# A change to a kernel

A Trainium2 kernel in raw Bass. Each change is traced through the code before it is run; then its result is given, and at the end why.

## The inputs

From the reference program:

~~~python
D_MODEL = 1024
BATCH = 1
SEQ = 128
DEPTH = 2
DEC_BATCH = 1
DEC_SEQ = 256
PAST_LEN = 128
GRID_W = 64
N_HEADS = 8
N_KV_HEADS = 4
HEAD_DIM = 64
KV_GROUP = N_HEADS // N_KV_HEADS
ROPE_THETA = 10000.0
Q_BLOCK = 128
ATTN_Q_W = N_HEADS * HEAD_DIM
ATTN_KV_W = N_KV_HEADS * HEAD_DIM
GMLP_GROUPS = 4
GMLP_CHUNK = 128
GMLP_GROUP_W = 128
GMLP_W = GMLP_GROUPS * GMLP_GROUP_W
DN_HEADS = 4
DN_DK = 128
DN_DV = 128
DN_W = DN_HEADS * DN_DV
DN_CHUNK = 64
CONV_K = 5
N_DIR = 2
N_BRANCH = 3
BRANCH_W = 512
IN_SIZES = (ATTN_Q_W, ATTN_KV_W, ATTN_KV_W, GMLP_W, GMLP_W, 3 * DN_W, N_DIR * DN_HEADS, N_DIR * DN_HEADS, DN_W, N_BRANCH * D_MODEL)
IN_W = sum(IN_SIZES)
FFN_DIM = 2816
N_EXPERTS = 8
TOP_K = 2
EXPERT_DIM = 1408
N_MOD = 6
EPS = 1e-6
kernel_name = 'hybrid_diffusion_prefix_trunk_step'
~~~

The reference program's inputs, by name, type and shape:

~~~text
x_prompt: float32 [1, 128, 1024]
x_sample: float32 [1, 256, 1024]
cache_attn_k: float32 [1, 2, 128, 4, 64]
cache_attn_v: float32 [1, 2, 128, 4, 64]
state_delta: float32 [1, 2, 2, 4, 128, 128]
c: float32 [1, 1024]
c_ctx: float32 [1024]
ada_w: float32 [2, 1024, 6144]
ada_b: float32 [2, 6144]
norms: float32 [2, 4, 1024]
w_in: float32 [2, 1024, 7184]
qk_norm: float32 [2, 2, 64]
gmlp_norm: float32 [2, 512]
gmlp_ws: float32 [2, 4, 128, 128]
gmlp_bs: float32 [2, 4, 128]
dn_conv: float32 [2, 5, 1536]
dn_a_log: float32 [2, 2, 4]
dn_dt_bias: float32 [2, 2, 4]
dn_norm: float32 [2, 128]
w_branch: float32 [2, 3, 512, 1024]
w_out: float32 [2, 1024, 1024]
ffn_w_gate: float32 [1, 1024, 2816]
ffn_w_up: float32 [1, 1024, 2816]
ffn_w_down: float32 [1, 2816, 1024]
moe_router: float32 [1, 1024, 8]
moe_w_gate: float32 [1, 8, 1024, 1408]
moe_w_up: float32 [1, 8, 1024, 1408]
moe_w_down: float32 [1, 8, 1408, 1024]
~~~

## The kernel

This version passes the check below. Parts that the changes do not touch are left out, as marked.

~~~python
import math
from contextlib import ExitStack
import numpy as np
import concourse.bass as bass
from concourse import mybir
F32 = mybir.dt.float32
F32R = mybir.dt.float32r
BF16 = mybir.dt.bfloat16
U32 = mybir.dt.uint32
I32 = mybir.dt.int32
ALU = mybir.AluOpType
ACT = mybir.ActivationFunctionType
AX = mybir.AxisListType
P = 128
D = 1024
KT = D // P
DEPTH = 2
CTX, LAT = 128, 256
TOK = CTX + LAT
NT = TOK // P
# ... lines 21 to 25 left out
FFN = 2816
NE, ED = 8, 1408
EPS = 1e-6
TOP_K, SLOTS = 2, P
NI = 1 + (TOP_K * TOK + (NE - 1) * (SLOTS - 1)) // SLOTS + 1
MIN_ITEMS = TOP_K * TOK // SLOTS
FG, FE = FFN // P, ED // P
C_QA, C_KA, C_U, C_V, C_DN, C_BA, C_Z, C_GATE = 0, 512, 1024, 1536, 2048, 3584, 3600, 4112
NSLOT = 4
SLOT = 4096
# ... lines 36 to 59 left out
def constants():
# ... lines 61 to 79 left out
    parts += [i <= j, np.tile(np.arange(P) + 1.0, (P, 1)), np.tile((e[None] < e[:, None]).reshape(1, -1), (P, 1)),
              np.tile(np.arange(NI), (P, 1))]
    return np.ascontiguousarray(np.concatenate([np.asarray(x, np.float32) for x in parts], 1))
NRES = 5 * P + 128 + 2 + 3 + NE
NMASK = 2 * len(LEVELS) * P
NROUTE = 2 * P + NE * NE + NI
NCST = NRES + NMASK + NROUTE
def build(nc, cst_d, x_prompt, x_sample, cache_k, cache_v, state_in, c, c_ctx, ada_w, ada_b, norms, w_in, qk_norm,
# ... lines 88 to 90 left out
    with ctx:
        def sb(name, n, dt=F32):
            return ctx.enter_context(nc.sbuf_tensor(name, [P, n], dt))
# ... lines 94 to 96 left out
        def sb_at(name, n):
            t = sb(name, n)
            place[name] = nc.sbuf_base - 4 * n
            return t
        def upper(name, where, first, n):
            return nc.alloc_sbuf_tensor_at(name, [P, n], F32R, offset=place[where] + 4 * first)
        ring = sb_at("ring", NSLOT * SLOT)
        H = sb_at("hT", KT * TOK)
# ... lines 105 to 111 stand in the diff
        rows = sb("rowsT", 64 + 96 + 24 + 120)
        modv = sb("modv", DEPTH * 96)
        sm = sb("small", 768)
        def v3(ap, a):
            return ap.rearrange("p (a b) -> p a b", a=a)
        hT, xT = v3(H[:, :], KT), v3(RX[:, 0:KT * TOK], KT)
        yT = v3(RX[:, 3072:6144], KT)
        sqT, sqP = v3(GT[:, 0:3072], KT), v3(CV[:, 0:3072], KT)
        gates = v3(GT[:, :], 24)
        pre = v3(GT[:, 0:12 * CROW], 12)
        dsq = v3(GT[:, 12 * CROW:12 * CROW + 8 * COUT], 8)
        cv = v3(CV[:, :], 12)
        vtok = CV[:, 8 * COUT:8 * COUT + 1536].rearrange("p (t h e) -> p t h e", t=NT, h=DNH)
        ktok = KK_[:, :].rearrange("p (t h e) -> p t h e", t=NT, h=DNH)
        oT = OT[:, :].rearrange("p (b k n) -> p b k n", b=3, k=4)
# ... lines 127 to 130 left out
        iota8 = cst[:, 773:773 + NE]
# ... lines 132 to 144 left out
        wsT = OT[:, 3072:3584]
        ggain = OT[:, 3584:4096]
        qkgain = OT[:, 4096:4224]
        asq = v3(OT[:, 0:2304], NT)
        kcache, vcache = GT[:, 8192:8448], GT[:, 8448:8704]
        wsraw = v3(GT[:, 8704:9216], 4)
        gsc = GT[:, 7168:7680]
        rt = [GT[:, 384 * i:384 * (i + 1)].rearrange("p (h a q) -> p h a q", h=12, a=2) for i in range(4)]
# ... lines 153 to 157 left out
        osum = v3(OT[:, 3072:4608], NT)
        zs = v3(CV[:, 0:1536], NT)
        merged = v3(CV[:, 1536:4608], KT)
        btmp = [RX[:, 6144 + 384 * i:6528 + 384 * i] for i in range(3)]
        sgb = v3(RX[:, 6144:6912], 2)
        ringS = upper("ring_split", "ring", 0, NSLOT * SLOT)
        hT_hi = v3(upper("hT_hi", "work", 7168, KT * TOK)[:, :], KT)
        hT_lo = v3(upper("hT_lo", "hT", 0, KT * TOK)[:, :], KT)
        hid_hi = v3(upper("hid_hi", "gates", 0, FG * TOK)[:, :], FG)
# ... lines 167 to 193 stand in the diff
        def small(n):
            off[0] += n
            assert off[0] <= 768
            return sm[:, off[0] - n:off[0]]
        ba = v3(small(48), NT)
        beta, gg, t1, t2, beg, edec, eg = (v3(small(24), NT) for _ in range(7))
        gcs = v3(small(24), NT)
        table = small(NI + 1).bitcast(I32)
        gm = small(48).rearrange("p (t c n) -> p t c n", t=NT, c=2)
        egl = small(48).rearrange("p (t c n) -> p t c n", t=NT, c=2)
        expa, dtb = small(8), small(8)
        ass, amx, anm, ars = small(36), small(24), small(24), small(24)
        vss, oss = small(3), small(12)
        m8, i8, i8f = small(24), small(24), small(24)
        oh0, oh1, comb = (v3(small(24), NT) for _ in range(3))
        baw = OT[:, 4224:4352]
        dngain = sb("dngain", DK)
        rs = sb("rstd", TOK)
        rtw = sb("routerw", KT * NE)
        B = [ctx.enter_context(nc.psum_tensor(f"bank{i}", [P, 512], F32)) for i in range(8)]
        s_slot = [sem(f"slot{i}_full") for i in range(NSLOT)]
# ... lines 215 to 225 stand in the diff
            if PER[name] * layer + n > 0:
                eng.wait_ge(S[name], PER[name] * layer + n)
        def linker(eng, step):
            n = [0]
            def link(ins):
                n[0] += 1
                ins.then_inc(step, 1)
                eng.wait_ge(step, n[0])
# ... lines 234 to 245 left out
        M_GU, M_DN, M_SLOT = 6, 4, 5
# ... lines 247 to 261 left out
        def freed(eng, unit):
# ... lines 263 to 265 left out
            if kind == "ada":
                eng.wait_ge(ada_mm, at[0] + 1)
            elif kind == "w":
                layer, i = at
                if i < 14:
                    wait(eng, "proj_mm", layer, WIN_END[i])
                elif i < 18:
                    wait(eng, "br_mm", layer, 2 * (i - 13))
                else:
                    wait(eng, "wo_mm", layer, 4 * (i - 17))
            elif at[0] < FF_GU:
                eng.wait_ge(gu_u, 2 * (at[0] + 1))
            else:
                eng.wait_ge(down_mm, at[0] - FF_GU + 1)
        FF_LOOP = 4
        def ff_arrived(eng, j, it):
            u = at_ring("ff", j)
            eng.wait_ge(s_slot[slot(u)], full(u) + ((full(u + 2 * FF_LOOP) - full(u)) * it if it is not None else 0))
        def ff_parts(j):
            u = at_ring("ff", j)
            r0, h0 = slot(u) * SLOT, slot(u + 1) * SLOT
            n, parts = (KT * 256, 2) if j < FF_GU else (FG * P, 1)
            return [(ring[:, r0 + g * n:r0 + (g + 1) * n], ringS[:, h0 + g * n:h0 + (g + 1) * n],
# ... lines 289 to 299 stand in the diff
            return ots_full if j % M_SLOT == M_SLOT - 1 else s_slot[slot(U_MOE + j % M_SLOT)]
        def m_full(j, i):
            s = j % M_SLOT
            at_start = 0 if s == M_SLOT - 1 else full(U_MOE + s - NSLOT)
            here = m_dmas(s) + (m_dmas(s + M_SLOT) if j >= M_SLOT else 0)
            return 16 * (m_dmas(s) + m_dmas(s + M_SLOT)) * i + at_start + 16 * here
        block = ctx.enter_context(nc.Block())
        @block.sync
        def _(sp):
            def load(unit, dst, src):
                sp.dma_start(dst, src).then_inc(s_slot[slot(unit)], 16)
            sp.dma_start(cst[:, :], cst_d[:, 0:NRES]).then_inc(cst_in, 16)
            xtok = v3(RX[:, 3072:6144], NT)
            sp.dma_start(xtok[:, 0], x_prompt[0]).then_inc(x_in, 16)
            sp.dma_start(xtok[:, 1:3], x_sample[0].rearrange("(t p) n -> p t n", p=P)).then_inc(x_in, 16)
            for u, (kind, *at) in enumerate(order):
                if u == 1:
                    sp.wait_ge(rows_in, 96)
                if kind == "w" and at[1] == 4:
                    wait(sp, "xn", at[0], 1)
                    wait(sp, "sq", at[0], 1)
                    sp.dma_start(xpark.rearrange("p (k n) -> p k n", k=KT), xT).then_inc(parked, 16)
# ... lines 322 to 339 left out
                elif at[0] < FF_GU:
                    d = ring[:, slot(u) * SLOT:(slot(u) + 1) * SLOT].rearrange("p (g k n) -> p g k n", g=2, k=KT)
# ... lines 342 to 347 left out
            def moe_load(e, j):
                ex = slice(0, 1) if e is None else bass.ds(e, 1)
                if j < M_GU:
                    n = 256 if j < M_GU - 1 else P
                    d = m_place(j)[:, 0:16 * n].rearrange("p (g k n) -> p g k n", g=2, k=KT)
                    for g, w in enumerate((moe_g, moe_u)):
                        src = w[0, ex, :, 256 * j:256 * j + n].rearrange("a (k p) n -> p (a k) n", p=P)
                        sp.dma_start(d[:, g], src).then_inc(m_sem(j), 16)
                else:
                    n0 = 256 * (j - M_GU)
                    src = moe_d[0, ex, :, n0:n0 + 256].rearrange("a (k p) n -> p (a k) n", p=P)
                    sp.dma_start(m_place(j)[:, 0:FE * 256].rearrange("p (k n) -> p k n", k=FE), src).then_inc(m_sem(j), 16)
            for j in range(4):
                freed(sp, U_MOE + j)
                moe_load(None, j)
# ... lines 363 to 381 stand in the diff
                sp.wait_ge(xo_ev, 2 * t + 2)
                dst = y_prompt[0] if t == 0 else y_sample[0, (t - 1) * P:t * P, :]
                sp.dma_start(dst, v3(GT[:, 0:3072], NT)[:, t]).then_inc(y_out, 16)
            sp.wait_ge(y_out, 16 * NT)
        @block.gpsimd
        def _(pool):
# ... lines 388 to 399 left out
            for layer in range(DEPTH):
                wait(pool, "x_new", layer, 0)
                for dst, src in ((v3(baw, KT), w_in[layer, :, C_BA:C_BA + 16].rearrange("(k p) n -> p k n", p=P)),
# ... lines 403 to 407 left out
                    pool.dma_start(dst, src).then_inc(lw_in, 16)
# ... lines 409 to 458 left out
                        pool.wait_ge(st_out, 32 * (layer + 1))
                        for d in range(2):
                            pool.dma_start(state[:, d], state_in[0, layer, d].rearrange("h k e -> k h e")).then_inc(st_in, 16)
                wait(pool, "s_or", layer, 6)
                wait(pool, "s_st", layer, 12)
                wait(pool, "oc_mm", layer, 3)
# ... lines 465 to 470 stand in the diff
        @block.tensor
        def _(pe):
            mm = nc.tensor.matmul
            def tr(out, in_):
                return nc.tensor.transpose(out, in_, ident)
# ... lines 476 to 480 left out
            for i in range(4):
                tr(B[0][:, i * P:(i + 1) * P], st[:, i]).then_inc(rt_mm, 1)
            pe.wait_ge(x_in, 32)
            xtok = v3(RX[:, 3072:6144], NT)
            for t in range(NT):
                for half in range(2):
                    for k in range(4):
                        last = tr(B[2 + 2 * t + half][:, k * P:(k + 1) * P], xtok[:, t, (4 * half + k) * P:(4 * half + k + 1) * P])
# ... lines 489 to 532 left out
            for layer in range(DEPTH):
# ... lines 534 to 562 left out
                for j in range(8):
                    if j >= 2:
                        wait(pe, "droot", layer, j - 1)
                    mm(B[2 + j % 2][:, 0:COUT], ones, dsq[:, j], start=True, stop=True).then_inc(S["dst"], 1)
                token_tiles(layer, T_UV + 3, unit(6))
                wait(pe, "g_ok", layer, 1)
                for t in range(NT):
                    c0 = 32 * t
# ... lines 571 to 616 left out
                def scores(i):
# ... lines 618 to 623 left out
                    mm(B[2 + i % 2][:, 0:P if t == 0 else TOK], q, keys, start=True, stop=True).then_inc(S["at_s"], 1)
# ... lines 625 to 803 left out
                def gate_up(j, it=None):
                    first = 2 * j + (2 * FF_LOOP * it if it is not None else 0)
                    parts = [(v3(hi, KT), v3(lo, KT)) for _, hi, lo in ff_parts(j)]
                    for r in range(2):
                        for g, (done, used) in enumerate(((gu_g, gu_s), (gu_u, gu_h))):
# ... lines 809 to 812 left out
                            hi, lo = parts[g]
                            split_product(B[2 * g + r][:, 0:TOK], lambda k: hi[:, k, r * P:(r + 1) * P],
                                          lambda k: lo[:, k, r * P:(r + 1) * P], hT_hi, hT_lo, KT).then_inc(done, 1)
                if layer == 0:
# ... lines 817 to 824 left out
                    for m in range(8):
# ... lines 826 to 829 left out
                        (_, hi, lo), = ff_parts(j)
                        split_product(B[4 + m % 2][:, 0:TOK], lambda k: v3(hi, FG)[:, k], lambda k: v3(lo, FG)[:, k],
                                      hid_hi, hid_lo, FG).then_inc(down_mm, 1)
                else:
                    pe.wait_ge(ada_cp, 2 * ADA_U)
                    for t in range(NT):
                        for k in range(KT):
                            last = mm(B[6][:, NE * t:NE * (t + 1)], hT[:, k, t * P:(t + 1) * P], v3(rtw[:, :], KT)[:, k],
                                      start=k == 0, stop=k == KT - 1)
                    last.then_inc(rl_mm, 1)
                    for n in range(2 * NT):
                        t, half = divmod(n, 2)
                        for k in range(4):
                            last = tr(B[H_BANK[n]][:, k * P:(k + 1) * P], hT[:, 4 * half + k, t * P:(t + 1) * P])
                        last.then_inc(ht_mm, 1)
                    pe.wait_ge(rl_ok, 1)
                    pe.wait_ge(route_in, 16)
                    for t in range(NT + 1):
                        c0 = 32 + NE * t
                        for a in range(min(t + 1, NT)):
# ... lines 850 to 862 stand in the diff
                        for m in range(KT):
                            pe.wait_ge(sc_ad, KT * i + (m if m else 1))
# ... lines 865 to 903 stand in the diff
            wait(pe, "x_new", DEPTH, 0)
            for t in range(NT):
                for half in range(2):
                    for k in range(4):
                        last = tr(B[2 + 2 * t + half][:, k * P:(k + 1) * P], xT[:, 4 * half + k, t * P:(t + 1) * P])
                    last.then_inc(xo_mm, 1)
        @block.scalar
        def _(act):
            go = nc.scalar.activation
            link = linker(act, act_step)
            def copy(out, in_):
                return go(out, in_, ACT.Copy)
            act.wait_ge(rt_ev, 4)
            go(rows[:, 160:176], rows[:, 160:176], ACT.Silu).then_inc(sc_ok, 1)
            for t in range(NT):
                for half in range(2):
                    act.wait_ge(xt_mm, 2 * t + half + 1)
                    copy(xT[:, 4 * half:4 * half + 4, t * P:(t + 1) * P], v3(B[2 + 2 * t + half][:, :], 4)).then_inc(xt_ev, 1)
            def square(src, dst):
                go(dst, src, ACT.Square).then_inc(S["sq"], 1)
# ... lines 924 to 934 left out
            def ada_copy(n, b, buf):
                act.wait_ge(ada_mm, n + 1)
                copy(ada_rows(n, buf), B[b + n % 2][0:2, :]).then_inc(ada_ev, 1)
            act.wait_ge(xt_ev, 2 * NT)
            for layer in range(DEPTH):
# ... lines 940 to 956 left out
                for j in range(12):
                    wait(act, "proj_mm", layer, j + 1)
                    copy(pre[:, j, 2:2 + CTX], B[j % 2][:, 0:CTX])
                    copy(pre[:, j, CTX + 6:CTX + 6 + LAT], B[j % 2][:, CTX:TOK]).then_inc(S["proj_ev"], 1)
# ... lines 961 to 963 left out
                for t in range(NT):
                    wait(act, "proj_mm", layer, T_A + t + 1)
                    for a in range(2):
                        src = B[(T_A + t) % 2][:, 256 * a:256 * a + 256].rearrange("p (b c d) -> p b c d", b=2, c=2)
                        dst = qkv[:, t, 256 * a:256 * a + 256].rearrange("p (c b d) -> p b c d", b=2, c=2)
# ... lines 969 to 983 left out
                wait(act, "conv", layer, 12)
# ... lines 985 to 988 left out
                go(GT[:, 12 * CROW:12 * CROW + 8 * COUT], CV[:, 0:8 * COUT], ACT.Square).then_inc(S["dsq"], 1)
                for j in range(8):
                    wait(act, "dst", layer, j + 1)
# ... lines 992 to 1007 left out
                for i in range(6):
                    wait(act, "kvt_mm", layer, i + 1)
                    dst = vtok[:, i] if i < 3 else ktok[:, i - 3]
                    copy(dst, v3(B[(5, 6, 7, 2, 3, 4)[i]][:, :], 4)).then_inc(S["kvt_ev"], 1)
                for i in range(6):
                    wait(act, "tr_mm", layer, i + 1)
                    if i < 3:
                        copy(qTt[:, :, i * P:(i + 1) * P], v3(B[2 + i][:, :], 4)).then_inc(S["tr_ev"], 1)
                    elif i < 5:
                        copy(kTt[:, :, 256 * (i - 3):256 * (i - 2)], v3(B[2 + i][:, :], 2)).then_inc(S["tr_ev"], 1)
                    else:
                        copy(wsT, B[7][:, :]).then_inc(S["tr_ev"], 1)
                for t in range(NT):
                    wait(act, "b_t", layer, t + 1)
                    copy(oT[:, 1, :, t * P:(t + 1) * P], v3(B[5 + t][:, :], 4)).then_inc(S["b_ev"], 1)
                n_at = NT * HEADS
                for i in range(n_at + 3):
# ... lines 1025 to 1033 left out
                    if 1 <= i <= n_at:
# ... lines 1035 to 1039 left out
                        copy(PTb[:, j % 2, 0:w], B[4 + j % 2][:, 0:w]).then_inc(S["at_pt"], 1)
                    if i >= 10 and i % 8 == 2:
                        t = i // 8 - 1
                        wait(act, "at_pv", layer, 8 * (t + 1))
                        copy(oT[:, 0, :, t * P:(t + 1) * P], v3(B[6 + t % 2][:, :], 4)).then_inc(S["at_o"], 1)
# ... lines 1045 to 1050 left out
                for pair in range(3):
# ... lines 1052 to 1058 left out
                    for s in range(1, len(LEVELS)):
                        gate()
                        for d in range(2):
                            wait(act, "d_w", layer, 10 * pair + 2 * (s - 1) + d + 1)
                            copy(dn(d, B_W), v3(B[2 + 3 * d][:, :], 4)).then_inc(S["d_we"], 1)
                    for d in range(2):
                        wait(act, "d_uw", layer, 2 * pair + d + 1)
                        copy(dn(d, B_VU), v3(B[2 + 3 * d][:, :], 4))
                        copy(dn(d, B_KW), v3(B[3 + 3 * d][:, :], 4)).then_inc(S["d_uwe"], 1)
# ... lines 1068 to 1072 left out
                go(RX[:, 6144:7680], OT[:, 3072:4608], ACT.Square).then_inc(S["oc_sq"], 1)
# ... lines 1074 to 1076 left out
                go(GT[:, :], GT[:, :], ACT.Sigmoid).then_inc(S["gsig"], 1)
                wait(act, "oc_mm", layer, 3)
                for t in range(NT):
                    copy(oT[:, 2, :, t * P:(t + 1) * P], v3(B[2 + t][:, :], 4)).then_inc(S["oc_ev"], 1)
                ada_copy(at["oc"][0], 6, KK_)
                for m in range(8):
                    wait(act, "wo_mm", layer, m + 1)
                    copy(yT[:, m], B[m % 2][:, 0:TOK]).then_inc(S["wo_ev"], 1)
# ... lines 1085 to 1100 left out
                if layer == 0:
                    def upper_parts(j, it=None):
# ... lines 1103 to 1105 left out
                        for raw, hi, _ in ff_parts(j):
                            copy(hi, raw).then_inc(w_hi, 1)
# ... lines 1108 to 1112 left out
                    copy(hT_hi[:, 0:4], hT[:, 0:4]).then_inc(hs_a, 1)
                    upper_parts(0)
                    unit(0)
                    with act.Fori(0, 2) as it:
                        for j in range(1, 1 + FF_LOOP):
                            unit(j, it)
                    for j in range(1 + 2 * FF_LOOP, FF_GU):
                        unit(j)
                    for m in range(1, 8):
# ... lines 1122 to 1151 stand in the diff
                for n in at["n4"]:
                    ada_copy(n, 6, ada_buf)
            for t in range(NT):
                for half in range(2):
                    act.wait_ge(xo_mm, 2 * t + half + 1)
                    copy(v3(GT[:, 0:3072], NT)[:, t, 512 * half:512 * (half + 1)], B[2 + 2 * t + half][:, :]).then_inc(xo_ev, 1)
        @block.vector
        def _(dve):
# ... lines 1160 to 1169 left out
            for i, (lo, n) in enumerate(((0, 64), (64, 96), (160, 24), (184, 120))):
                dve.wait_ge(rt_mm, 4)
                v.tensor_copy(rows[:, lo:lo + n], B[0][:, i * P:i * P + n]).then_inc(rt_ev, 1)
# ... lines 1173 to 1176 left out
            def ada_take(n, b):
                layer, i = divmod(n, ADA_U)
                dve.wait_ge(ada_t, n + 1)
                dst = mod[:, layer].rearrange("p a k s -> p (a k) s")[:, 4 * i:4 * i + 4]
                v.tensor_tensor(dst, v3(B[b + n % 2][:, 0:8], 4), bc(adab[:, layer, 4 * i:4 * i + 4], 2), ALU.add).then_inc(ada_cp, 1)
# ... lines 1182 to 1210 left out
            for layer in range(DEPTH):
# ... lines 1212 to 1219 left out
                for j in range(12):
# ... lines 1221 to 1227 left out
                    ins.then_inc(S["conv"], 1)
# ... lines 1229 to 1302 left out
                for pair in range(3):
# ... lines 1304 to 1331 left out
                    for step in range(2):
                        for d in range(2):
# ... lines 1334 to 1337 left out
                            v.tensor_tensor(dn(d, B_VN)[r], dn(d, B_VU)[r], v3(B[2 + 3 * d][r, :], 4), ALU.subtract).then_inc(S["s_vn"], 1)
# ... lines 1339 to 1382 left out
                def hidden(idx, r):
                    dve.wait_ge(gu_s, idx + 1)
                    dve.wait_ge(gu_u, idx + 1)
                    hi, lo = (x[:, bass.ds(idx, 1)].rearrange("p a n -> p (a n)") for x in (hid_hi, hid_lo))
                    v.tensor_tensor(hidf[:, r], B[2 + r][:, 0:TOK], sgb[:, r], ALU.mult).then_inc(gu_f, 1)
                    dve.wait_ge(gu_f, idx + 1)
                    v.tensor_copy(hi, hidf[:, r]).then_inc(gu_hi, 1)
                    dve.wait_ge(gu_hi, idx + 1)
                    v.tensor_tensor(lo, hidf[:, r], hi.bitcast(F32), ALU.subtract).then_inc(gu_h, 1)
                def lower_parts(j, it=None):
                    for g, (raw, hi, lo) in enumerate(ff_parts(j)):
                        dve.wait_ge(w_hi, ff_part(j, it, g))
                        v.tensor_tensor(lo, raw, hi.bitcast(F32), ALU.subtract).then_inc(w_lo, 1)
# ... lines 1396 to 1399 left out
                if layer == 0:
                    wait(dve, "h_v", layer, 8)
                    link(v.tensor_copy(hT_hi[:, 4:8], hT[:, 4:8]))
                    v.tensor_tensor(hT_lo[:, 4:8], hT[:, 4:8], hT_hi[:, 4:8].bitcast(F32), ALU.subtract).then_inc(hs_ok, 1)
                    dve.wait_ge(hs_a, 1)
                    v.tensor_tensor(hT_lo[:, 0:4], hT[:, 0:4], hT_hi[:, 0:4].bitcast(F32), ALU.subtract).then_inc(hs_ok, 1)
# ... lines 1406 to 1418 left out
                else:
# ... lines 1420 to 1428 left out
                    v.tensor_tensor(m8[:, 1::8], m8[:, 1::8], m8[:, 0::8], ALU.subtract).then_inc(rl_c, 1)
# ... lines 1430 to 1434 left out
                    for t in range(NT):
                        for j, (oh, pk) in enumerate(((oh0, sel), (oh1, picked))):
                            c0 = 8 * t + j
                            v.tensor_scalar(oh[:, t], iota8, i8f[:, c0:c0 + 1], m8[:, c0:c0 + 1], ALU.is_equal, ALU.mult)
                            last = v.tensor_scalar(pk[:, t], iota8, i8f[:, c0:c0 + 1], None, ALU.is_equal)
# ... lines 1440 to 1442 left out
                    for half in range(2):
                        v.memset(ytok[:, 512 * half:512 * (half + 1)], 0.0).then_inc(yt_ok, 1)
                    v.memset(scatT, 0.0).then_inc(wt_ev, 1)
                    dve.wait_ge(rk_mm, 1)
                    v.tensor_tensor(rank, v3(B[6][:, 32:56], NT), sel, ALU.mult)
                    link(v.tensor_copy(cnt, B[6][:, 56:64]))
                    link(v.tensor_scalar(nit, cnt, 0.0, None, ALU.is_gt))
                    for n in range(1, NT):
                        link(v.scalar_tensor_tensor(nit, cnt, float(SLOTS * n), nit, ALU.is_gt, ALU.add))
                    link(v.tensor_scalar(nit[:, 0:1], nit[:, 0:1], 1.0, None, ALU.max))
                    link(v.tensor_tensor(tri8, before, nit.unsqueeze(1).to_broadcast([P, NE, NE]), ALU.mult))
                    link(v.tensor_reduce(e_lo, tri8, AX.X, ALU.add))
                    link(v.tensor_tensor(e_hi, e_lo, nit, ALU.add))
                    lo, hi = (x.unsqueeze(1).to_broadcast([P, NI, NE]) for x in (e_lo, e_hi))
                    v.tensor_tensor(own, lo, bc(item, NE), ALU.is_le)
                    link(v.tensor_tensor(own2, hi, bc(item, NE), ALU.is_gt))
                    link(v.tensor_tensor(own, own, own2, ALU.mult))
                    link(v.tensor_tensor(own2, own, iota8.unsqueeze(1).to_broadcast([P, NI, NE]), ALU.mult))
                    link(v.tensor_reduce(it_e, own2, AX.X, ALU.add))
                    v.tensor_copy(table[:, 0:NI], it_e)
                    v.tensor_copy(table[:, NI:NI + 1], e_hi[:, NE - 1:NE]).then_inc(tbl_ok, 1)
                    link(v.tensor_tensor(own2, own, lo, ALU.mult))
                    link(v.tensor_reduce(it_lo, own2, AX.X, ALU.add))
                    link(v.tensor_tensor(it_lo, item, it_lo, ALU.subtract))
                    link(v.tensor_scalar(it_lo, it_lo, float(SLOTS), None, ALU.mult))
                    own4 = own.unsqueeze(2).to_broadcast([P, NI, NT, NE])
                    link(v.tensor_tensor(oprod, own4, rank.unsqueeze(1).to_broadcast([P, NI, NT, NE]), ALU.mult))
                    link(v.tensor_reduce(it_rank, oprod, AX.X, ALU.add))
                    v.tensor_tensor(it_rank, it_rank, bc(it_lo, NT), ALU.subtract)
                    link(v.tensor_tensor(oprod, own4, comb.unsqueeze(1).to_broadcast([P, NI, NT, NE]), ALU.mult))
                    link(v.tensor_reduce(it_comb, oprod, AX.X, ALU.add))
                    def of_item(x, i):
                        ap = x[:, bass.ds(i, 1)].rearrange("p a t -> p (a t)")
                        return ap.unsqueeze(2).to_broadcast([P, NT, SLOTS])
                    def choose(i):
                        v.tensor_tensor(esel, slot1.unsqueeze(1).to_broadcast([P, NT, SLOTS]), of_item(it_rank, i),
                                        ALU.is_equal).then_inc(sel_ok, 1)
                    def add_up(i):
                        dve.wait_ge(sc_ad, KT * i + 1)
# ... lines 1482 to 1502 stand in the diff
                for n in at["n4"]:
                    ada_take(n, 6)
_INS = ["x_prompt", "x_sample", "cache_attn_k", "cache_attn_v", "state_delta", "c", "c_ctx", "ada_w", "ada_b", "norms", "w_in",
        "qk_norm", "gmlp_norm", "gmlp_ws", "gmlp_bs", "dn_conv", "dn_a_log", "dn_dt_bias", "dn_norm", "w_branch", "w_out",
        "ffn_w_gate", "ffn_w_up", "ffn_w_down", "moe_router", "moe_w_gate", "moe_w_up", "moe_w_down"]
_OUTS = [(1, CTX, D), (1, LAT, D), (1, DEPTH, CTX, KVH, HD), (1, DEPTH, CTX, KVH, HD), (1, DEPTH, 2, DNH, DK, DK)]
def kernel(**inputs):
# ... lines 1510 to 1523 left out
    return tuple(r.results[0][f"out_{i}"] for i in range(len(_OUTS)))
~~~

## The check

Each version is built for the chip and then run in the instruction-level simulator with its race detector on. The run must end, and the outputs must be finite and agree with the reference within bounds. A version can fail by a data race, a semaphore race, a deadlock, NaN or inf, wrong values, a read of memory that it has not written, or a refusal by the build. The simulator fills memory that was never written with NaN and refuses most reads of bytes that still belong to an earlier tile. The race detector takes semaphore waits and drains, with what follows from them, as order. Queue order serves between TensorE's matmuls and transposes, except in the row-tile case below; on another engine it does not order a compute instruction's write after an earlier compute instruction's read, whatever the distance. It also counts as data races, when nothing orders them, two engines on one PSUM bank and 32-partition quadrant, reads included; two matmuls from different row tiles of one tiling mode into one bank and quadrant; and two Pool instructions in which different Q7 cores both read or both write the same 16 partitions, the cores being counted from each operand's start partition. A wait on an engine's compute instruction covers its earlier compute instructions. Most reads of SBUF or PSUM bytes last written under another tensor's name are refused, padding included.

## Change 1, to the kernel above

~~~diff
--- before.py
+++ after.py
@@ -105,7 +105,7 @@
         GT = sb_at("gates", 24 * TOK)
         CV = sb_at("conv", 12 * COUT)
         KK_ = sb("ktok", NT * 512)
-        OT = sb("oT", 12 * TOK)
+        OT = sb_at("oT", 12 * TOK)
         RX = sb_at("work", 10240)
         cst = sb("cst", NRES)
         lmask = sb("lmask", 2 * len(LEVELS) * P, BF16)
@@ -167,27 +167,39 @@
         hid_lo = v3(upper("hid_lo", "conv", 0, FG * TOK)[:, :], FG)
         hidf = v3(GT[:, FG * TOK:FG * TOK + 2 * TOK], 2)
         ada_buf = RX[:, 6144:7168]
-        m_off = [0]
+        m_off = [0, 0]
         def gt(n):
             m_off[0] += n
             assert m_off[0] <= 9216
             return GT[:, m_off[0] - n:m_off[0]]
-        ehid, xg = v3(gt(FE * SLOTS), FE), v3(gt(KT * SLOTS), KT)
+        def gt_split(name, n):
+            m_off[0] += n
+            assert m_off[0] <= 9216
+            return upper(name, "gates", m_off[0] - n, n)[:, :]
+        def kk(n):
+            m_off[1] += n
+            assert m_off[1] <= NT * 512
+            return KK_[:, m_off[1] - n:m_off[1]]
+        xg_hi, xg_lo = (v3(gt_split(f"xg_{p}", KT * SLOTS), KT) for p in ("hi", "lo"))
+        ehid_hi, ehid_lo = (v3(gt_split(f"ehid_{p}", FE * SLOTS), FE) for p in ("hi", "lo"))
+        ehid = v3(gt(2 * 256), 2)
         ytok, scatT = gt(D), gt(TOK)
         esel, wsel = v3(gt(NT * SLOTS), NT), v3(gt(NT * SLOTS), NT)
-        esg = v3(gt(4 * P), 2)
+        esg = v3(gt(2 * 256), 2)
         route = gt(NROUTE)
+        it_rank, it_comb = v3(gt(NI * NT), NI), v3(gt(NI * NT), NI)
         tri, slot1 = route[:, 0:P], route[:, P:2 * P]
         before, item = v3(route[:, 2 * P:2 * P + NE * NE], NE), route[:, 2 * P + NE * NE:NROUTE]
-        sel2 = gt(NT * NE).rearrange("p (t e) -> p t e", t=NT), gt(NT * NE).rearrange("p (t e) -> p t e", t=NT)
-        rank = v3(gt(NT * NE), NT)
-        cnt, nit, e_lo, e_hi = (gt(NE) for _ in range(4))
-        tri8 = v3(gt(NE * NE), NE)
-        own, own2 = v3(gt(NI * NE), NI), v3(gt(NI * NE), NI)
-        it_e, it_lo = gt(NI), gt(NI)
-        oprod = gt(NI * NT * NE).rearrange("p (i t e) -> p i t e", i=NI, t=NT)
-        it_rank, it_comb = v3(gt(NI * NT), NI), v3(gt(NI * NT), NI)
-        h2tok = v3(CV[:, 0:3072], NT)
+        sel2 = tuple(kk(NT * NE).rearrange("p (t e) -> p t e", t=NT) for _ in range(2))
+        rank = v3(kk(NT * NE), NT)
+        cnt, nit, e_lo, e_hi = (kk(NE) for _ in range(4))
+        tri8 = v3(kk(NE * NE), NE)
+        own, own2 = v3(kk(NI * NE), NI), v3(kk(NI * NE), NI)
+        it_e, it_lo = kk(NI), kk(NI)
+        oprod = kk(NI * NT * NE).rearrange("p (i t e) -> p i t e", i=NI, t=NT)
+        w_upper = upper("w_upper_a", "work", 6144, SLOT), upper("w_upper_b", "conv", 0, SLOT)
+        otS = upper("oT_split", "oT", 0, SLOT)
+        h2tok = v3(H[:, :], NT)
         def ada_rows(n, buf):
             return buf[0:2, 512 * (n % 2):512 * (n % 2 + 1)]
         off = [0]
@@ -215,11 +227,11 @@
         S = {n: sem(n) for n in PER}
         (cst_in, mask_in, rows_in, x_in, bf_ok, rt_mm, rt_ev, sc_ok, xt_mm, xt_ev, ada_mm, ada_ev, ada_t, ada_cp, mod_ok, lw_in, cache_in, dn_in, parked,
          unparked, kv_out, st_out, st_in, y_out, gu_g, gu_u, gu_s, gu_f, gu_hi, gu_h, hs_a, hs_ok, w_hi, w_lo, down_mm, down_ev, rl_mm, rl_c, rl_e, rl_ok, rk_mm, tbl_ok, ht_mm, ht_ev, route_in,
-         ots_full, mg_mm, msg_ok, mh_ok, wsel_ok, sel_ok, ga_mm, ga_ev, wt_mm, wt_ev, dn_mm, yt_ok, sc_mm, sc_ad,
+         ots_full, mw_hi, mv_lo, mp_lo, th_mm, hh_ok, hl_ok, ga_lo, mg_mm, msg_ok, mh_ok, wsel_ok, sel_ok, ga_mm, ga_ev, wt_mm, wt_ev, dn_mm, yt_ok, sc_mm, sc_ad,
          xo_mm, xo_ev, sp_turn, act_step, dve_step, pool_step) = (sem(n) for n in (
             "cst_in mask_in rows_in x_in bf_ok rt_mm rt_ev sc_ok xt_mm xt_ev ada_mm ada_ev ada_t ada_cp mod_ok lw_in cache_in dn_in parked "
             "unparked kv_out st_out st_in y_out gu_g gu_u gu_s gu_f gu_hi gu_h hs_a hs_ok w_hi w_lo down_mm down_ev rl_mm rl_c rl_e rl_ok rk_mm tbl_ok ht_mm ht_ev route_in "
-            "ots_full mg_mm msg_ok mh_ok wsel_ok sel_ok ga_mm ga_ev wt_mm wt_ev dn_mm yt_ok sc_mm sc_ad "
+            "ots_full mw_hi mv_lo mp_lo th_mm hh_ok hl_ok ga_lo mg_mm msg_ok mh_ok wsel_ok sel_ok ga_mm ga_ev wt_mm wt_ev dn_mm yt_ok sc_mm sc_ad "
             "xo_mm xo_ev sp_turn act_step dve_step pool_step").split())
         H_BANK = (0, 1, 3, 4, 5, 7)
         def wait(eng, name, layer, n):
@@ -289,11 +301,43 @@
                      ringS[:, r0 + g * n:r0 + (g + 1) * n]) for g in range(parts)]
         def ff_part(j, it, g):
             return 2 * FF_LOOP * it + 2 * j + g + 1 if it is not None else 2 * min(j, FF_GU) + max(j - FF_GU, 0) + g + 1
-        def m_place(j):
+        def m_place(j, split=False):
             if j % M_SLOT == M_SLOT - 1:
-                return OT[:, 0:SLOT]
+                return (otS if split else OT)[:, 0:SLOT]
             k = slot(U_MOE + j % M_SLOT)
-            return ring[:, k * SLOT:(k + 1) * SLOT]
+            return (ringS if split else ring)[:, k * SLOT:(k + 1) * SLOT]
+        M_HALF = 2
+        G_IT, D_IT = M_HALF * M_GU, M_HALF * M_DN
+        def m_shape(j):
+            return (2, KT, 256 if j < M_GU - 1 else P) if j < M_GU else (1, FE, 256)
+        def m_tiles(j, h):
+            k = m_shape(j)[1]
+            return range(0, (k + 1) // 2) if h == 0 else range((k + 1) // 2, k)
+        def m_view(ap, j):
+            g, k, n = m_shape(j)
+            return ap[:, 0:g * k * n].rearrange("p (g k n) -> p g k n", g=g, k=k)
+        def m_half(ap, j, h):
+            ks = m_tiles(j, h)
+            return m_view(ap, j)[:, :, ks.start:ks.stop].rearrange("p g k n -> p g (k n)")
+        def m_used(eng, j, h, i):
+            if j < M_GU:
+                eng.wait_ge(mg_mm, G_IT * i + M_HALF * j + h + 1)
+            else:
+                eng.wait_ge(dn_mm, D_IT * i + M_HALF * (j - M_GU) + h + 1)
+        def m_upper(act, j, h, i):
+            if h == 0:
+                act.wait_ge(m_sem(j), m_full(j, i))
+            nc.scalar.activation(m_half(w_upper[j % 2], j, h), m_half(m_place(j), j, h), ACT.Copy).then_inc(mw_hi, 1)
+        def m_lower(eng, op, j, h, i, done):
+            eng.wait_ge(mw_hi, M_HALF * (M_GU + M_DN) * i + M_HALF * j + h + 1)
+            op.tensor_tensor(m_half(m_place(j, True), j, h), m_half(m_place(j), j, h), m_half(w_upper[j % 2], j, h).bitcast(F32),
+                             ALU.subtract).then_inc(done, 1)
+        V_IT, POOL_U = M_HALF * 8, (M_GU, M_GU + 1)
+        def m_split(pe, j, h, i):
+            if j in POOL_U:
+                pe.wait_ge(mp_lo, M_HALF * (len(POOL_U) * i + (j - M_GU)) + h + 1)
+            else:
+                pe.wait_ge(mv_lo, V_IT * i + M_HALF * (j if j < M_GU else j - len(POOL_U)) + h + 1)
         def m_dmas(j):
             return 2 if j < M_GU else 1
         def m_sem(j):
@@ -363,19 +407,17 @@
             wait(sp, "br_mm", 1, 8)
             moe_load(None, 4)
             for j in range(M_SLOT, M_GU + M_DN):
-                sp.wait_ge(mg_mm, j - M_SLOT + 1)
+                m_used(sp, j - M_SLOT, 1, 0)
                 moe_load(None, j)
             sp.wait_ge(tbl_ok, 1)
             n_items = sp.value_load(table[0:1, NI:NI + 1], min_val=MIN_ITEMS, max_val=NI - 1)
             with sp.Fori(1, n_items) as i:
                 e = sp.value_load(table[0:1, bass.ds(i, 1)], min_val=0, max_val=NE - 1)
                 for j in range(M_GU + M_DN):
-                    if j == 0:
-                        sp.wait_ge(mg_mm, M_GU * i)
-                    elif j < M_SLOT:
-                        sp.wait_ge(dn_mm, M_DN * i + (j - M_DN))
+                    if j < M_SLOT:
+                        m_used(sp, j + M_SLOT, 1, i - 1)
                     else:
-                        sp.wait_ge(mg_mm, M_GU * i + (j - M_SLOT + 1))
+                        m_used(sp, j - M_SLOT, 1, i)
                     sp.sem_inc(sp_turn, 1)
                     moe_load(e, j)
             for t in range(NT):
@@ -465,6 +507,12 @@
                 pool.dma_start(xT, xpark.rearrange("p (k n) -> p k n", k=KT)).then_inc(unparked, 16)
             wait(pool, "br_ev", 1, 8)
             pool.dma_start(route, cst_d[:, NRES + NMASK:NCST]).then_inc(route_in, 16)
+            pool.wait_ge(tbl_ok, 1)
+            n_items = pool.value_load(table[0:1, NI:NI + 1], min_val=MIN_ITEMS, max_val=NI - 1)
+            with pool.Fori(0, n_items) as i:
+                for j in POOL_U:
+                    for h in range(M_HALF):
+                        m_lower(pool, nc.gpsimd, j, h, i, mp_lo)
             pool.wait_ge(unparked, 16 * DEPTH)
             pool.wait_ge(kv_out, 32 * DEPTH)
             pool.wait_ge(st_out, 32 * DEPTH)
@@ -850,13 +898,12 @@
                             last = mm(B[6][:, c0:c0 + NE], tri if a == t else ones, sel2[0][:, a], start=a == 0,
                                       stop=a == min(t, NT - 1))
                     last.then_inc(rk_mm, 1)
-                    def gather():
-                        for m in range(KT):
+                    def gather(half):
+                        for m in range(4 * half, 4 * half + 4):
                             for t in range(NT):
-                                last = mm(B[4 + m // 4][:, (m % 4) * P:(m % 4 + 1) * P], h2tok[:, t, m * P:(m + 1) * P], esel[:, t],
+                                last = mm(B[4 + half][:, (m % 4) * P:(m % 4 + 1) * P], h2tok[:, t, m * P:(m + 1) * P], esel[:, t],
                                           start=t == 0, stop=t == NT - 1)
-                            if m % 4 == 3:
-                                last.then_inc(ga_mm, 1)
+                        last.then_inc(ga_mm, 1)
                     def scatter(i):
                         pe.wait_ge(yt_ok, 2 * i + 2)
                         pe.wait_ge(wt_ev, i + 1)
@@ -865,39 +912,52 @@
                             mm(B[6 + m % 2][:, 0:TOK], ytok[:, m * P:(m + 1) * P], scatT, start=True, stop=True).then_inc(sc_mm, 1)
                     pe.wait_ge(ht_ev, 2 * NT)
                     pe.wait_ge(sel_ok, 1)
-                    gather()
+                    gather(0)
+                    gather(1)
+                    def product(out, j, h, x_hi, x_lo):
+                        hi, lo = m_view(w_upper[j % 2], j), m_view(m_place(j, True), j)
+                        n_k = m_shape(j)[1]
+                        for k in m_tiles(j, h):
+                            mm(out, x_hi[:, k], hi[:, :, k], start=k == 0, stop=False)
+                            mm(out, x_hi[:, k], lo[:, :, k], start=False, stop=False)
+                            last = mm(out, x_lo[:, k], hi[:, :, k], start=False, stop=k == n_k - 1)
+                        return last
+                    def turn_hidden(j, i):
+                        pe.wait_ge(mh_ok, M_GU * i + j + 1)
+                        if j >= 2:
+                            pe.wait_ge(hl_ok, M_GU * i + j - 1)
+                        for m in range(m_shape(j)[2] // P):
+                            last = tr(B[2 + j % 2][:, m * P:(m + 1) * P], ehid[:, j % 2, m * P:(m + 1) * P])
+                        last.then_inc(th_mm, 1)
                     n_items = pe.value_load(table[0:1, NI:NI + 1], min_val=MIN_ITEMS, max_val=NI - 1)
                     with pe.Fori(0, n_items) as i:
-                        pe.wait_ge(ga_ev, 2 * i + 2)
+                        pe.wait_ge(ga_lo, 2 * i + 2)
                         for j in range(M_GU):
-                            n = 256 if j < M_GU - 1 else P
-                            pe.wait_ge(m_sem(j), m_full(j, i))
                             if j >= 2:
                                 pe.wait_ge(mh_ok, M_GU * i + j - 1)
-                            w = m_place(j)[:, 0:16 * n].rearrange("p (g k n) -> p g k n", g=2, k=KT)
-                            for g in range(2):
-                                for m in range(n // P):
-                                    for k in range(KT):
-                                        c0 = g * n + m * P
-                                        last = mm(B[j % 2][:, c0:c0 + SLOTS], w[:, g, k, m * P:(m + 1) * P], xg[:, k],
-                                                  start=k == 0, stop=k == KT - 1)
-                            last.then_inc(mg_mm, 1)
+                            out = B[j % 2][:, 0:2 * m_shape(j)[2]].rearrange("p (g n) -> p g n", g=2)
+                            for h in range(M_HALF):
+                                m_split(pe, j, h, i)
+                                product(out, j, h, xg_hi, xg_lo).then_inc(mg_mm, 1)
                             if j == 0:
                                 scatter(i)
+                            else:
+                                turn_hidden(j - 1, i)
                         pe.wait_ge(sel_ok, i + 2)
                         pe.wait_ge(sc_ad, KT * i + KT)
                         for t in range(NT):
                             last = tr(B[6][:, t * P:(t + 1) * P], wsel[:, t])
                         last.then_inc(wt_mm, 1)
-                        gather()
-                        pe.wait_ge(mh_ok, M_GU * i + M_GU)
-                        for j in range(M_DN):
-                            pe.wait_ge(m_sem(M_GU + j), m_full(M_GU + j, i))
-                            w = m_place(M_GU + j)[:, 0:FE * 256].rearrange("p (k n) -> p k n", k=FE)
-                            for k in range(FE):
-                                last = mm(B[2 + j // 2][:, 256 * (j % 2):256 * (j % 2 + 1)], ehid[:, k], w[:, k], start=k == 0,
-                                          stop=k == FE - 1)
-                            last.then_inc(dn_mm, 1)
+                        gather(0)
+                        turn_hidden(M_GU - 1, i)
+                        gather(1)
+                        pe.wait_ge(hl_ok, M_GU * i + M_GU)
+                        for j in range(M_GU, M_GU + M_DN):
+                            c0 = 256 * (j - M_GU)
+                            out = B[2 + c0 // 512][:, c0 % 512:c0 % 512 + 256].rearrange("p (g n) -> p g n", g=1)
+                            for h in range(M_HALF):
+                                m_split(pe, j, h, i)
+                                product(out, j, h, ehid_hi, ehid_lo).then_inc(dn_mm, 1)
                     scatter(n_items)
                 sum_squares(layer, 4, sqP)
                 ada_units(at["n4"], 6, ada_buf)
@@ -1122,30 +1182,54 @@
                         upper_parts(FF_GU + m)
                     act.wait_ge(down_ev, 8)
                 else:
+                    act.wait_ge(ht_mm, 2 * NT)
                     for n in range(2 * NT):
-                        act.wait_ge(ht_mm, n + 1)
                         copy(h2tok[:, n // 2, 512 * (n % 2):512 * (n % 2 + 1)], B[H_BANK[n]][:, :]).then_inc(ht_ev, 1)
                     act.wait_ge(rl_c, 1)
                     go(m8[:, 1::8], m8[:, 1::8], ACT.Exp).then_inc(rl_e, 1)
                     def gathered(i):
                         for half in range(2):
                             act.wait_ge(ga_mm, 2 * i + half + 1)
-                            copy(xg[:, 4 * half:4 * half + 4], v3(B[4 + half][:, :], 4)).then_inc(ga_ev, 1)
-                    gathered(0)
-                    n_items = act.value_load(table[0:1, NI:NI + 1], min_val=MIN_ITEMS, max_val=NI - 1)
-                    with act.Fori(0, n_items) as i:
+                            copy(xg_hi[:, 4 * half:4 * half + 4], v3(B[4 + half][:, :], 4)).then_inc(ga_ev, 1)
+                    def hidden_upper(j, i):
+                        act.wait_ge(th_mm, M_GU * i + j + 1)
+                        n = m_shape(j)[2] // P
+                        copy(ehid_hi[:, 2 * j:2 * j + n], v3(B[2 + j % 2][:, 0:n * P], n)).then_inc(hh_ok, 1)
+                    def ahead(j, h, i):
+                        m_used(act, j, h, i)
+                        j2, i2 = (j + 2, i) if j + 2 < M_GU + M_DN else (j + 2 - M_GU - M_DN, i + 1)
+                        m_upper(act, j2, h, i2)
+                    def item_upper(i, last):
                         for j in range(M_GU):
-                            n = 256 if j < M_GU - 1 else P
-                            act.wait_ge(mg_mm, M_GU * i + j + 1)
+                            ahead(j, 0, i)
+                            n = m_shape(j)[2]
+                            act.wait_ge(mg_mm, G_IT * i + M_HALF * (j + 1))
                             if j >= 2:
                                 act.wait_ge(mh_ok, M_GU * i + j - 1)
                             go(esg[:, j % 2, 0:n], B[j % 2][:, 0:n], ACT.Silu).then_inc(msg_ok, 1)
+                            ahead(j, 1, i)
+                            if j:
+                                hidden_upper(j - 1, i)
                         act.wait_ge(wt_mm, i + 1)
                         copy(scatT, B[6][:, 0:TOK]).then_inc(wt_ev, 1)
+                        hidden_upper(M_GU - 1, i)
                         gathered(i + 1)
-                        for half in range(2):
-                            act.wait_ge(dn_mm, M_DN * i + 2 * half + 2)
-                            copy(ytok[:, 512 * half:512 * (half + 1)], B[2 + half][:, :]).then_inc(yt_ok, 1)
+                        for j in range(M_GU, M_GU + M_DN):
+                            if j < M_GU + 2 or not last:
+                                for h in range(M_HALF):
+                                    ahead(j, h, i)
+                            if j % 2:
+                                half = (j - M_GU) // 2
+                                act.wait_ge(dn_mm, D_IT * i + M_HALF * 2 * (half + 1))
+                                copy(ytok[:, 512 * half:512 * (half + 1)], B[2 + half][:, :]).then_inc(yt_ok, 1)
+                    for j in range(2):
+                        for h in range(M_HALF):
+                            m_upper(act, j, h, 0)
+                    gathered(0)
+                    n_items = act.value_load(table[0:1, NI:NI + 1], min_val=MIN_ITEMS, max_val=NI - 1)
+                    with act.Fori(0, n_items - 1) as i:
+                        item_upper(i, False)
+                    item_upper(n_items - 1, True)
                     act.wait_ge(sc_ad, KT * n_items + KT + 1)
                 square(yT, sqP)
                 root(layer, 4)
@@ -1482,21 +1566,52 @@
                         for m in range(KT):
                             dve.wait_ge(sc_mm, KT * i + m + 1)
                             v.tensor_tensor(yT[:, m], B[6 + m % 2][:, 0:TOK], yT[:, m], ALU.add).then_inc(sc_ad, 1)
-                    choose(0)
-                    n_items = dve.value_load(table[0:1, NI:NI + 1], min_val=MIN_ITEMS, max_val=NI - 1)
-                    with dve.Fori(0, n_items) as i:
+                    def lower(j, i):
+                        for h in range(M_HALF):
+                            m_lower(dve, v, j, h, i, mv_lo)
+                    def gathered(i):
+                        for half in range(2):
+                            dve.wait_ge(ga_ev, 2 * i + half + 1)
+                            ks = slice(4 * half, 4 * half + 4)
+                            v.tensor_tensor(xg_lo[:, ks], v3(B[4 + half][:, :], 4), xg_hi[:, ks].bitcast(F32),
+                                            ALU.subtract).then_inc(ga_lo, 1)
+                    def hidden_lower(j, i):
+                        dve.wait_ge(hh_ok, M_GU * i + j + 1)
+                        n = m_shape(j)[2] // P
+                        ks = slice(2 * j, 2 * j + n)
+                        v.tensor_tensor(ehid_lo[:, ks], v3(B[2 + j % 2][:, 0:n * P], n), ehid_hi[:, ks].bitcast(F32),
+                                        ALU.subtract).then_inc(hl_ok, 1)
+                    def item_lower(i, last):
                         dve.wait_ge(sel_ok, i + 1)
                         dve.wait_ge(ga_mm, 2 * i + 2)
                         v.tensor_tensor(wsel, esel, of_item(it_comb, i), ALU.mult).then_inc(wsel_ok, 1)
                         dve.wait_ge(wsel_ok, i + 1)
                         choose(i + 1)
                         for j in range(M_GU):
-                            n = 256 if j < M_GU - 1 else P
+                            if j + 2 < M_GU:
+                                lower(j + 2, i)
+                            n = m_shape(j)[2]
                             dve.wait_ge(msg_ok, M_GU * i + j + 1)
-                            dst = GT[:, 2 * j * SLOTS:2 * j * SLOTS + n]
-                            v.tensor_tensor(dst, B[j % 2][:, n:2 * n], esg[:, j % 2, 0:n], ALU.mult).then_inc(mh_ok, 1)
+                            v.tensor_tensor(ehid[:, j % 2, 0:n], B[j % 2][:, n:2 * n], esg[:, j % 2, 0:n], ALU.mult).then_inc(mh_ok, 1)
                             if j == 0:
                                 add_up(i)
+                            else:
+                                hidden_lower(j - 1, i)
+                        hidden_lower(M_GU - 1, i)
+                        gathered(i + 1)
+                        for j in (M_GU + 2, M_GU + 3):
+                            lower(j, i)
+                        if not last:
+                            for j in range(2):
+                                lower(j, i + 1)
+                    choose(0)
+                    lower(0, 0)
+                    gathered(0)
+                    lower(1, 0)
+                    n_items = dve.value_load(table[0:1, NI:NI + 1], min_val=MIN_ITEMS, max_val=NI - 1)
+                    with dve.Fori(0, n_items - 1) as i:
+                        item_lower(i, False)
+                    item_lower(n_items - 1, True)
                     add_up(n_items)
                     dve.wait_ge(sc_ad, KT * n_items + KT + 1)
                 add_branch(layer, 4, 5, 2)
~~~

### Trace

1. The hunks in order.
 - `OT` becomes placed (`sb_at`).
 - The MoE scratch in `GT` is re-laid: `xg` and `ehid` get F32R hi and lo forms. Routing scratch moves to `KK_`, `w_upper_a` lies on `work` 6144.., `w_upper_b` on `conv` 0.., `otS` on `oT`, and `h2tok` on `H`.
 - New semaphores are `mw_hi`, `mv_lo`, `mp_lo`, `th_mm`, `hh_ok`, `hl_ok`, `ga_lo`.
 - Helpers `m_shape`, `m_half`, `m_used`, `m_upper`, `m_lower` and `m_split` are added.
 - SP's reload waits go through `m_used`.
 - Pool gets a loop of subtractions for units 6 and 7.
 - PE: gather by halves, swapped operands, split products, `turn_hidden` on banks 2 and 3.
 - ACT: `ahead`, `hidden_upper`, last item peeled.
 - DVE: `lower`, `hidden_lower`, `gathered`, last item peeled.

2. Do the new areas fit? NI = 1 + 1657//128 + 1 = 14. In `GT`: 2048 for `xg`, 2816 for the split hidden gives 4864, then `ehid` 5376, `ytok` 6400, `scatT` 6784, `esel` and `wsel` 7552, `esg` 8064, `route` 8398, item tables 8482. That is under 9216. In `KK_`: 48+24+32+64+224+28+336 = 756, under 1536. `w_upper_a` ends at 6144+4096 = 10240, exactly the end of `RX`. No new SBUF tensor is added beyond overlays.

3. Is `h2tok` on `H` overwritten while `hT` is read? ACT now waits `ht_mm, 2 * NT`, the last of the six groups of transposes, before its first copy. The router matmuls precede those on PE, and the Trainium skill (TensorE page) gives matmuls in-order completion. Closed. `KK_` last held `ada` rows. PE's `wait_ge(ada_cp, 2 * ADA_U)` precedes the router, so the routing scratch comes later.

4. SP reloads. Item i, j=0: `m_used(sp, 5, 1, i-1)` gives `mg_mm` 12(i-1)+10+1+1 = 12i, all gate products of the earlier item. j=4: `m_used(9,1,i-1)` gives `dn_mm` 8(i-1)+6+2 = 8i. j=5: `m_used(0,1,i)` gives 12i+2. Each covers PE's last use of that slot. PE had waited for the lower part, which had waited for the upper part, so ACT, DVE and Pool reads are covered too.

5. Banks 0 and 1. PE at j>=2 waits `mh_ok` 6i+j-1, the DVE read of j-2. ACT reads first, and DVE reads after `msg_ok`. For j=0 of the next item, `turn_hidden(5)` has already waited `mh_ok` 6i+6. Each half continues one accumulation: `start` is true only at k=0 and stop at the last k. Output `[p,2,256]` is 512 fp32, one bank.

6. Banks 2 and 3. `turn_hidden(2)` waits `hl_ok` 6i+1, i.e. hidden 0 was read by ACT and then DVE (`hh_ok`). Before down, `hl_ok` 6i+6 is waited. Is `turn_hidden(0, i+1)` unguarded against the `ytok` copy? `scatter(i+1)` runs earlier and waits `yt_ok` 2i+4, two memsets plus 2(i+1) copies. Closed. Banks 4 and 5: `ga_lo` 2i+2 is waited before the item's products, hence before the next gather; DVE reads after `ga_ev`.

7. The upper-part buffers. There are two, `w_upper[j % 2]`, written two units ahead:
 `m_used(act, j, h, i)` then `m_upper(act, j2, h, i2)`, with j2 = j+2. The wait is for half h of unit j only. Does half h of unit j+2 lie inside half h of unit j? `m_view` lays out g, k, n by the unit's own shape.
 - Units 0 to 4, shape (2,8,256): half 0 is columns 0-1023 and 2048-3071; half 1 is 1024-2047 and 3072-4095.
 - Unit 5, shape (2,8,128): half 0 is 0-511 and 1024-1535; half 1 is 512-1023 and 1536-2047.
 - Units 6 to 9, shape (1,11,256): half 0 is k 0-5, columns 0-1535; half 1 is 1536-2815.
 For j=0,1,2 the halves coincide. For j=3 they do not.

8. j=3, i=0. ACT's `ahead(3, 0, 0)` waits `mg_mm` 0+6+0+1 = 7, the first half of unit 3. It then writes `w_upper_b` columns 0-511 and 1024-1535 with unit 5. PE's second half of unit 3 reads `hi[:, :, k]` for k = 4..7, columns 1024-2047 and 3072-4095. Columns 1024-1535 (k = 4, 5 of g = 0) are shared. That product increments `mg_mm` to 8, one more than ACT waited for.

9. Could another wait order them? `m_upper` at h=0 also waits `m_full(5, 0)`. SP issued that load after `m_used(sp, 0, 1, 0)`, `mg_mm` 2. That says nothing of unit 3's second half. The wait for `mg_mm` 8 (`G_IT * i + M_HALF * (j + 1)`) comes after `ahead(j, 0, i)` in ACT's order. The wait on `mh_ok` covers j-2 only. PE before the second half waits `mv_lo` 0+6+1+1 = 8, which needs `mw_hi` 8 from ACT's unit 3 upper; that orders ACT's earlier write, not the later one. Nothing orders PE's read and ACT's overwrite. DVE's subtraction for (3,1) also reads these columns, but it comes before DVE's `mh_ok` 2, for which PE waits before the first half of unit 3, so `mg_mm` 7 implies it finished.

10. The same at j=4: `ahead(4, 0, i)` waits `mg_mm` 12i+9 and writes unit 6's columns 0-1535 of `w_upper_a`, while (4,1) occupies 1024-2047 and 3072-4095. At j=5, (7,0) writes 0-1535 over unit 5's half 1 at 512-1023. For the next item, (8,0)→(0,0) writes 2048-3071 over (8,1) at 1536-2815. The mismatch repeats in every item.

11. Does something fail before that? `mv_lo` counts: units 0-5 use 12, units 8 and 9 use indices 6 and 7, and `V_IT` = 16, in DVE's order. `mw_hi`: ACT writes 0..9 in order, 20 per item, and the peeled item stops after unit 9. `mp_lo` is 4 per item. DVE's `lower(j+2)` precedes `mh_ok` j, but ACT's `ahead(j, 1, i)` needs only `mg_mm`, so no cycle appears. Each semaphore keeps one incrementing engine.

12. Pool's operands are SBUF only, 128 partitions from partition 0, so each core keeps its own 16 partitions. The output is F32R; the Trainium skill does not say whether that is refused there. The `table` read follows `tbl_ok`.

13. Ranking. Certain under a detector that takes only waits as order: ACT's upper write for unit 5 half 0 against PE's read of unit 3 half 1 in `w_upper_b`, in the first item. Wrong values are a possible result of the same overlap but rank behind it. A build refusal on Pool's F32R output is only a possibility. The forecast is a data race.

Verdict before the run: it fails with a data race (chance of passing: 4 in 100).

### Result

The version failed with a data race.

~~~text
RaceCondition: Single-core race (core 0)
WRITE(w_upper_b_59) without proper synchronization with prior op READ(w_upper_b_59) which is PE instruction #5144, but this WRITE is only synchronized with PE instructions through #5141.
Prior Instruction I-6503 :  PE Matmult out=[dt.float32@bank1_set:[[512, 128], [1, 512]]] in=[dt.float32r@w_upper_b_59_set+1024:[[4096, 128], [2048, 2], [1, 256]], dt.float32r@xg_lo_55_set+512:[[1024, 128], [1, 128]]] start_tensor_calc=False stop_tensor_calc=False tile_size=(128, 128) tile_position=(0, 0) 
Current Instruction I-8171 : ACT Activation wait:S[slot2_full]>=R[Activation_tmp_8168] out=[dt.float32r@w_upper_b_59_set:[[4096, 128], [1024, 2], [1, 512]]] in=[dt.float32@ring_set+8192:[[16384, 128], [1024, 2], [1, 512]], 0, 1, 0] func=ActivationFunctionType.Copy  update:S[mw_hi]++1
~~~

## Why change 1 failed

Another version passed the same check. Against the failing version (the hunks that bear on the fault; 4 others are left out):

~~~diff
--- before.py
+++ after.py
@@ -1196,8 +1196,8 @@
                         n = m_shape(j)[2] // P
                         copy(ehid_hi[:, 2 * j:2 * j + n], v3(B[2 + j % 2][:, 0:n * P], n)).then_inc(hh_ok, 1)
                     def ahead(j, h, i):
-                        m_used(act, j, h, i)
                         j2, i2 = (j + 2, i) if j + 2 < M_GU + M_DN else (j + 2 - M_GU - M_DN, i + 1)
+                        m_used(act, j, h if m_shape(j) == m_shape(j2) else 1, i)
                         m_upper(act, j2, h, i2)
                     def item_upper(i, last):
                         for j in range(M_GU):
~~~

The buffer `w_upper[j % 2]` is refilled two units ahead. In `ahead`, `m_used(act, j, h, i)` waits for the same half of unit j, but `m_view` lays each unit out by its own shape. For j=3, h=0, i=0, ACT waits `mg_mm` 7 and copies unit 5, shape (2,8,128), into `w_upper_b` columns 0-511 and 1024-1535. PE's half 1 of unit 3, shape (2,8,256), still reads columns 1024-2047 and 3072-4095.

The message shows both. The write at offset 0 is `[1024, 2], [1, 512]`. The read at +1024 with `xg_lo` at +512 is k=4. PE #5141 is k=3's last product, the one that raised `mg_mm` to 7; #5144 is k=4's third. They share columns 1024-1279.

The repair waits `h if m_shape(j) == m_shape(j2) else 1`, so where shapes differ ACT waits for all of unit j (`mg_mm` 8 here). PE's products follow the lower-part waits, so those reads are covered too. This cures the race.

The deciding rule, that only waits and drains, with what follows from them, order two engines, is in the check; the Trainium skill's architecture overview says that engines synchronize only through semaphores and calls unsynced concurrent access a real hazard. A chip could multiply by overwritten weights; not run.

The trace in hindsight. The forecast was right, with the real cause. Steps 7 to 9 decided it: unit 3 to unit 5, `mg_mm` 7 against 8, shared columns 1024-1535; the reported read is their k=4 part.

Step 11 is false in "Each semaphore keeps one incrementing engine": `yt_ok` and `wt_ev` are raised by DVE memsets and by ACT copies, as step 6 itself counts for `yt_ok`.

Step 10's further overlaps have the same cause, and the passing version's shape test covers them. Step 12's doubt is settled for the build by this version itself: it is built before it is run, and it reached the race detector, so the F32R output on Pool was not refused. Step 3's claim about `ada` rows in `KK_` rested partly on left-out lines.

To carry over. When a buffer is refilled half by half behind its reader, compare the column ranges of the old and new occupant's halves wherever their shapes differ. A wait on the same half number frees only the old occupant's columns.
